# A change to a kernel

A Trainium2 kernel in raw Bass. Each change is traced through the code before it is run; then its result is given, and at the end why.

## The inputs

From the reference program:

~~~python
D_MODEL = 1024
BATCH = 1
SEQ = 2048
DEPTH = 1
CTX_LEN = 256
GRID_W = 64
D_MIX = D_MODEL
HEAD_DIM = 64
D_POOL = D_MIX // 4
D_RWKV = (D_MIX - D_POOL) // 2
D_HGRN = D_MIX - D_POOL - D_RWKV
POOL_WINDOWS = (2, 4, 8, 16)
N_POOL_GROUPS = len(POOL_WINDOWS)
POOL_GROUP = D_POOL // N_POOL_GROUPS
H_RWKV = D_RWKV // HEAD_DIM
H_HGRN = D_HGRN // HEAD_DIM
LORA_W = 64
LORA_A = 64
N_DIR = 2
HGRN_CHUNK = 32
D_RWKV_IN = 3 * D_RWKV + N_DIR * (LORA_W + LORA_A)
D_IN = D_POOL + D_RWKV_IN + 2 * D_HGRN + N_DIR * D_HGRN + D_MIX
ALPHA = float((2 * DEPTH) ** 0.25)
BETA = float((8 * DEPTH) ** -0.25)
LN_EPS = 1e-5
GN_EPS = 64e-5
RMS_EPS = 1e-6
DEPTH_2 = 2
INNER = D_MODEL
A_WIDTH = INNER // 2
B_WIDTH = INNER - A_WIDTH
B_HEADS = B_WIDTH // HEAD_DIM
B_KV_HEADS = B_HEADS // 4
KV_WIDTH = B_KV_HEADS * HEAD_DIM
CONV_WIDTH = 31
Q_BLOCK = 128
ROPE_THETA = 10000.0
C_WIDTH = INNER // 2
C_GROUPS = 4
C_GROUP_DIM = C_WIDTH // C_GROUPS
D_WIDTH = INNER - C_WIDTH
NA_ROWS = 8
def setup_inputs(seed=0):
    out = dict(first_inputs(seed))
    for name, value in second_inputs(seed + 1).items():
        if name != "x":
            out[name + "_2"] = value
    return out
def setup_inputs(seed=0):
    import zlib
    import numpy as np
    out = dict(_drawn_inputs(seed))
    spreads = {}
    factors = {'ctx': 3.826,
     'c_ctx': 3.764,
     'mod_b': 3.835,
     'pool_scale': 4.452,
     'rwkv_w_up': 3.406,
     'rwkv_a0': 8.0,
     'rwkv_gn_g': 7.727,
     'rwkv_gn_b': 8.0,
     'hgrn_norm_g': 7.279,
     'ln_b': 2.872,
     'ctx_2': 4.484,
     'ab_b_ada_2': 8.0,
     'ab_norm_g_2': 8.0,
     'ab_conv_b_2': 8.0,
     'ab_ln_g_2': 8.0,
     'ab_ln_b_2': 8.0,
     'ab_q_norm_g_2': 8.0,
     'ab_k_norm_g_2': 8.0,
     'cd_b_ada_2': 8.0,
     'cd_norm_g_2': 6.981,
     'cd_rpb_2': 8.0}
    for name, (base, spread) in spreads.items():
        noise = np.random.default_rng([zlib.crc32(name.encode()), seed]).standard_normal(out[name].shape)
        drawn = base * np.exp(spread * noise) if base else spread * noise
        out[name] = jnp.asarray(drawn.astype(out[name].dtype))
    for name, factor in factors.items():
        out[name] = (out[name] * factor).astype(out[name].dtype)
    return out
~~~

## The kernel

This version passes the check below. Parts that the changes do not touch are left out, as marked.

~~~python
from contextlib import ExitStack
import numpy as np
import concourse.bass as bass
from concourse import mybir
from concourse.alu_op_type import AluOpType as ALU
F32 = mybir.dt.float32
F32R = mybir.dt.float32r
ACT = mybir.ActivationFunctionType
AX = mybir.AxisListType.X
ds = bass.ds
P = 128
D = 1024
KT = D // P
SEQ = 2048
CTX = 256
T = SEQ + CTX
NT = 512
# ... lines 18 to 26 left out
    def sb(self, name, shape, dt=F32):
        return self.ctx.enter_context(self.nc.sbuf_tensor(f"{self.name}_{name}", list(shape), dt))
    def banks(self, n):
        return [self.ctx.enter_context(self.nc.psum_tensor(f"{self.name}_bank{i}", [P, NT], F32)) for i in range(n)]
    def sem(self, name):
        self.all_sems.append(self.nc.alloc_semaphore(f"{self.name}_{name}"))
        return self.all_sems[-1]
    def sems(self, name, n):
        return [self.sem(f"{name}{i}") for i in range(n)]
class Chain:
    def __init__(self, eng, sem):
        self.eng, self.sem, self.done, self.base, self.n = eng, sem, 0, 0, 0
    def body(self, i, per):
        self.per, self.base, self.n = per, self.done + i * per, 0
    def end(self, count):
        assert self.n == self.per, (self.n, self.per)
        self.done += count * self.per
        self.base, self.n = self.done, 0
# ... lines 45 to 58 left out
        ps = s.banks(2)
        cond_in, act_ready = s.sem("cond_in"), s.sem("act_ready")
        w_full, w_free = s.sems("w_full", 2), s.sems("w_free", 2)
        o_full, o_out = s.sems("o_full", 2), s.sems("o_out", 2)
# ... lines 63 to 108 left out
def split_high(eng, high, x):
    return eng.tensor_copy(high, x)
def split_low(eng, low, x, high):
    return eng.tensor_tensor(low, x, high.bitcast(F32), ALU.subtract)
def split_product(nc, out, lhs, rhs, start, stop):
    nc.tensor.matmul(out, lhs[0], rhs[0], start=start, stop=False)
    nc.tensor.matmul(out, lhs[0], rhs[1], start=False, stop=False)
    return nc.tensor.matmul(out, lhs[1], rhs[0], start=False, stop=stop)
def norm_project(nc, name, x_lat, x_ctx, mod, gain, w, out, groups, ident, eps):
# ... lines 118 to 120 left out
    with ExitStack() as ctx:
        s = Scope(nc, ctx, name)
        hT = [s.sb(f"hT_{part}", [P, KT, T], F32R) for part in ("high", "low")]
        with ExitStack() as ctx1:
# ... lines 125 to 132 left out
            ag = [s1.sb(f"ag{u}", [P, 2]) for u in range(2)]
            va = [s1.sb(f"va{u}", [P, 1]) for u in range(2)]
            sd = [s1.sb(f"sd{u}", [P, 1]) for u in range(2)]
            hf = [s1.sb(f"h{u}", [P, KT, P]) for u in range(2)]
            ps = s1.banks(4)
            split, high_ready, pool_turn = s1.sems("split", 2), s1.sems("high_ready", 2), s1.sem("pool_turn")
            aggr_turn = s1.sem("aggr_turn")
            const_in, fac_ready, chain = s1.sem("const_in"), s1.sem("fac_ready"), s1.sem("chain")
            x_full, xn_full = s1.sems("x_full", 2), s1.sems("xn_full", 2)
            var_ready, sd_ready = s1.sems("var_ready", 2), s1.sems("sd_ready", 2)
            tr_full, lo_free, hi_free = s1.sems("tr_full", 4), s1.sems("lo_free", 2), s1.sems("hi_free", 2)
            NCONST = 5 if gain is None else 6
            with nc.Block() as block:
# ... lines 146 to 175 left out
                def _(act):
                    act.wait_ge(const_in, 16 * NCONST)
                    act.wait_ge(fac_ready, 1)
                    for _, r, t0, rounds, before in SPANS:
                        with act.Fori(0, rounds) as i:
                            for u in range(2):
                                act.wait_ge(var_ready[u], i + before + 1)
                                nc.scalar.activation(sd[u][:], va[u][:], ACT.Sqrt).then_inc(sd_ready[u], 1)
                                act.wait_ge(tr_full[2 * u + 1], i + before + 1)
                                act.wait_ge(split[u], i + before)
                                for j in range(4):
                                    k = 4 + j
                                    e = nc.scalar.activation(hf[u][:, k, :],
                                                             ps[2 * u + 1][:, j * P:(j + 1) * P], ACT.Identity,
                                                             bias=mv[:, r, 0, k:k + 1], scale=fac[:, r, k:k + 1])
                                e.then_inc(hi_free[u], 1)
                @block.gpsimd
                def _(pool):
                    for _, _, t0, rounds, before in SPANS:
                        with pool.Fori(0, rounds) as i:
                            for u in range(2):
# ... lines 197 to 199 left out
                                pool.sem_inc(pool_turn, 1)
                                split_high(nc.gpsimd, hT[0][:, :, to], hf[u][:]).then_inc(high_ready[u], 1)
                                pool.wait_ge(high_ready[u], i + before + 1)
                                split_low(nc.gpsimd, hT[1][:, :, to], hf[u][:], hT[0][:, :, to]).then_inc(split[u], 1)
                @block.vector
                def _(dve):
                    link = Chain(dve, chain)
                    dve.wait_ge(const_in, 16 * NCONST)
                    if gain is None:
                        nc.vector.tensor_scalar(fac[:], mv[:, :, 1, :], 1.0, None, ALU.add).then_inc(fac_ready, 1)
# ... lines 210 to 215 left out
                    for _, r, t0, rounds, before in SPANS:
                        with dve.Fori(0, rounds) as i:
                            link.body(i, 6 if gain is None else 8)
                            for u in range(2):
                                dve.wait_ge(x_full[u], (i + before + 1) * 16)
# ... lines 221 to 223 left out
                                dve.sem_inc(aggr_turn, 1)
                                link(nc.vector.bn_aggr(ag[u][:], st[u][:]))
                                if gain is None:
                                    nc.vector.tensor_scalar(va[u][:], ag[u][:, 1:2], eps, None, ALU.add).then_inc(var_ready[u], 1)
                                else:
                                    link(nc.vector.scalar_tensor_tensor(va[u][:], ag[u][:, 0:1], ag[u][:, 0:1], ag[u][:, 1:2],
                                                                        ALU.mult, ALU.add))
                                    nc.vector.tensor_scalar(va[u][:], va[u][:], eps, None, ALU.add).then_inc(var_ready[u], 1)
                                dve.wait_ge(sd_ready[u], i + before + 1)
# ... lines 233 to 247 left out
        w_sb = [s.sb(f"w{u}", [P, KT, P]) for u in range(2)]
        w_part = [[s.sb(f"w{u}_{part}", [P, KT, P], F32R) for part in ("high", "low")] for u in range(2)]
        high_ready, w_split, w_used, pool_turn = s.sems("w_high_ready", 2), s.sems("w_split", 2), s.sems("w_used", 2), s.sem("pool_turn")
        o = [s.sb(f"o{u}", [P, T]) for u in range(2)]
        ps = s.banks(5)
        w_full, o_out = s.sems("w_full", 2), s.sems("o_out", 2)
        b_full, b_free = s.sems("b_full", 5), s.sems("b_free", 5)
        wv = w.rearrange("(k p) n -> p k n", p=P)
        def chunks(with_ctx):
            return list(enumerate(CHUNKS if with_ctx else CHUNKS[:-1]))
        def spans():
            by_slot, tiles, with_c = [0, 0], 0, 0
# ... lines 260 to 269 left out
        with nc.Block() as block:
            @block.sync
            def _(sp):
                for m0, slots, rounds, _, before, _, _ in spans():
                    with sp.Fori(0, rounds) as i:
                        for u in range(slots):
                            sp.wait_ge(w_split[u], i + before[u])
                            sp.dma_start(w_sb[u][:], wv[:, :, ds((i * slots + u + m0) * P, P)]).then_inc(w_full[u], 16)
            @block.gpsimd
            def _(pool):
                for _, slots, rounds, _, before, _, _ in spans():
                    with pool.Fori(0, rounds) as i:
                        for u in range(slots):
                            pool.wait_ge(w_full[u], (i + before[u] + 1) * 16)
                            pool.wait_ge(w_used[u], i + before[u])
                            pool.sem_inc(pool_turn, 1)
                            split_high(nc.gpsimd, w_part[u][0][:], w_sb[u][:]).then_inc(high_ready[u], 1)
                            pool.wait_ge(high_ready[u], i + before[u] + 1)
                            split_low(nc.gpsimd, w_part[u][1][:], w_sb[u][:], w_part[u][0][:]).then_inc(w_split[u], 1)
            @block.tensor
            def _(pe):
                for _, slots, rounds, with_ctx, before, tb, cb in spans():
                    with pe.Fori(0, rounds) as i:
                        for u in range(slots):
                            pe.wait_ge(w_split[u], i + before[u] + 1)
                            for c, (t0, n) in chunks(with_ctx):
                                pe.wait_ge(b_free[c], i * slots + u + (cb if c == 4 else tb))
                                for k in range(KT):
                                    mm = split_product(nc, ps[c][:, 0:n], [a[:, k, :] for a in w_part[u]], [a[:, k, t0:t0 + n] for a in hT],
                                                       k == 0, k == KT - 1)
                                mm.then_inc(b_full[c], 1)
                            pe.wait_ge(b_full[c], i * slots + u + 1 + (cb if c == 4 else tb))
                            pe.sem_inc(w_used[u], 1)
            def copy_out(eng, copy, i, u, slots, with_ctx, tb, cb, mine):
                for c, (t0, n) in chunks(with_ctx):
                    if c in mine:
                        eng.wait_ge(b_full[c], i * slots + u + 1 + (cb if c == 4 else tb))
                        copy(o[u][:, t0:t0 + n], ps[c][:, 0:n]).then_inc(b_free[c], 1)
            @block.vector
            def _(dve):
                for _, slots, rounds, with_ctx, before, tb, cb in spans():
                    with dve.Fori(0, rounds) as i:
                        for u in range(slots):
                            dve.wait_ge(o_out[u], (i + before[u]) * 16)
                            copy_out(dve, nc.vector.tensor_copy, i, u, slots, with_ctx, tb, cb, (0, 2, 4))
            @block.scalar
            def _(act):
                for m0, slots, rounds, with_ctx, before, tb, cb in spans():
                    with act.Fori(0, rounds) as i:
                        for u in range(slots):
                            act.wait_ge(o_out[u], (i + before[u]) * 16)
                            copy_out(act, nc.scalar.copy, i, u, slots, with_ctx, tb, cb, (1, 3))
                            for c, _ in chunks(with_ctx):
                                act.wait_ge(b_free[c], i * slots + u + 1 + (cb if c == 4 else tb))
                            width = T if with_ctx else SEQ
# ... lines 325 to 342 stand in the diff
        o = [s.sb(f"o{u}", [P, D]) for u in range(2)]
        st = [s.sb(f"st{u}", [P, 2, 6]) for u in range(2)]
        ag = [s.sb(f"ag{u}", [P, 2]) for u in range(2)]
# ... lines 346 to 485 stand in the diff
    WP = W + 2 * POOL_PAD
    with ExitStack() as ctx:
        s = Scope(nc, ctx, "pool")
        u = [s.sb(f"u{t}", [P, ROWS, WP]) for t in range(2)]
        a1, a2, a4, a8 = (s.sb(f"a{k}", [P, ROWS, WP]) for k in (1, 2, 4, 8))
        pooled = [s.sb(f"pooled{t}", [P, ROWS, W]) for t in range(2)]
        cnt = s.sb("cnt", [P, 2, W])
        wd = s.sb("wd", [P, 2, P])
        sc = s.sb("sc", [P, 2])
        o = [s.sb(f"o{t}", [P, SEQ]) for t in range(2)]
        ps = s.banks(4)
        zeroed, const_in, u_in = s.sem("zeroed"), s.sem("const_in"), s.sem("u_in")
        chain, pooled_ready, prod, scaled, stored = (s.sem(n) for n in ("chain", "pooled_ready", "prod", "scaled", "stored"))
        with nc.Block() as block:
            @block.sync
            def _(sp):
# ... lines 502 to 510 left out
                for t in range(2):
                    sp.wait_ge(scaled, 4 * (t + 1))
                    sp.dma_start(yT[t * P:(t + 1) * P, 0:SEQ], o[t][:]).then_inc(stored, 16)
                sp.wait_ge(stored, 32)
            @block.vector
            def _(dve):
                link = Chain(dve, chain)
# ... lines 518 to 521 left out
                for t in range(2):
                    for dst, src, lo, hi, r in ((a1, u[t], 1, WP, (-1, 0)), (a2, a1, 2, WP - 1, (-1, 1)),
                                                (a4, a2, 4, WP - 3, (-2, 2)), (a8, a4, 8, WP - 7, (-4, 4))):
                        if t == 0 and dst in (a4, a8):
                            continue
                        link(nc.vector.tensor_tensor(dst[:, :, lo:hi], src[:, :, lo + r[0]:hi + r[0]],
                                                     src[:, :, lo + r[1]:hi + r[1]], ALU.add))
                    for h, sums in enumerate(((a1, a2), (a4, a8))[t]):
                        q = slice(h * HD, (h + 1) * HD)
# ... lines 531 to 535 left out
            def _(pe):
                for t in range(2):
                    pe.wait_ge(pooled_ready, t + 1)
                    for c in range(4):
                        if t:
                            pe.wait_ge(scaled, c + 1)
                        nc.tensor.matmul(ps[c][:], wd[:, t, :], pooled[t][:, c * 8:(c + 1) * 8, :].rearrange("p r w -> p (r w)"),
                                         start=True, stop=True).then_inc(prod, 1)
            @block.scalar
            def _(act):
                for t in range(2):
                    for c in range(4):
                        act.wait_ge(prod, 4 * t + c + 1)
                        nc.scalar.activation(o[t][:, c * NT:(c + 1) * NT], ps[c][:], ACT.Copy, scale=sc[:, t:t + 1]).then_inc(scaled, 1)
D_R = 384
MT_R = D_R // P
# ... lines 552 to 558 left out
def rwkv_inputs(nc, PT, row0, shift, w0, w_up, a0, a_up, k_k, k_a, r_k, head_ones, seg, R, E, bonusT):
# ... lines 560 to 562 left out
    with ExitStack() as ctx:
# ... lines 564 to 567 left out
        al, be, ka, rh = (s.sb(n, [P, T]) for n in ("al", "be", "ka", "rh"))
# ... lines 569 to 573 left out
        eps_col = s.sb("eps", [P, 1])
        ho, sgm = s.sb("ho", [P, P]), s.sb("sgm", [P, 2, T])
        ps = s.banks(8)
        const_in, raw_in, raw_used = s.sem("const_in"), s.sems("raw_in", 2), s.sems("raw_used", 2)
        chain, achain = s.sem("chain"), s.sem("achain")
# ... lines 579 to 591 left out
        with nc.Block() as block:
            @block.sync
            def _(sp):
                def col(dst, src):
                    sp.dma_start(dst, src, allow_slow_non_contiguous=True).then_inc(const_in, 16)
# ... lines 597 to 616 left out
            def _(pool):
# ... lines 618 to 620 left out
                for m in range(MT_R):
                    for d in range(2):
# ... lines 623 to 628 left out
                        pool.sem_inc(dir_used, 1)
# ... lines 630 to 635 left out
            def _(dve):
# ... lines 637 to 658 left out
                for m in range(MT_R):
# ... lines 660 to 668 left out
                    for d in range(2):
# ... lines 670 to 689 left out
                        wv = w[:, :].rearrange("p (c t) -> p c t", t=P)[:, :, at]
# ... lines 691 to 788 left out
        x_in, x_used = s.sems("x_in", MT_R), s.sems("x_used", MT_R)
# ... lines 790 to 984 left out
        chain, achain = s.sem("chain"), s.sem("achain")
# ... lines 986 to 1223 left out
        chain = s.sem("chain")
# ... lines 1225 to 1374 left out
        ps = s.banks(8)
        const_in, pads, g_in, u_in, gated, sig = (s.sem(n) for n in ("const_in", "pads", "g_in", "u_in", "gated", "sig"))
        dg_ready, tap_prod, tap_out, chain, conv_done = (s.sem(n) for n in ("dg_ready", "tap_prod", "tap_out", "chain", "conv_done"))
# ... lines 1378 to 1546 left out
        const_in, chain = s.sem("const_in"), s.sem("chain")
# ... lines 1548 to 1551 left out
        o_full, o_norm, ot_out = s.sem("o_full"), s.sem("o_norm"), s.sem("ot_out")
# ... lines 1553 to 1571 left out
                def body(kv, h, pair, u):
                    qk.load(sp, h, QK[ds(h * HD, HD), :], QK[ds(kv * HD + NH * HD, HD), :])
                    sp.wait_ge(in_used[u], pair)
                    sp.dma_start(vt[u][:], VT[ds(kv * HD, HD), :]).then_inc(in_full[u], 16)
# ... lines 1576 to 1616 left out
                def body(kv, h, pair, u):
                    pe.wait_ge(in_full[u], (pair + 1) * 16)
                    for g, tiles in enumerate(VG):
                        b, n = grp(h, g)
                        pe.wait_ge(t_free[b], n)
                        pe.sem_inc(turn_, 1)
                        for j, kt in enumerate(tiles):
                            tr = nc.tensor.transpose(tb[b][:, j * HD:(j + 1) * HD], vt[u][:, kt * P:(kt + 1) * P], idn[0:HD, 0:HD])
                        tr.then_inc(t_full[b], 1)
                    pe.wait_ge(qk.ready[u], pair + 1)
                    for c in range(5):
                        score(h, u, 0, c)
                    pe.wait_ge(v_ready, (h + 1) * len(VG))
                    for t in range(QT):
                        step(h, u, t)
                    b, n = grp(h, NGRP - 1)
                    pe.wait_ge(t_free[b], n)
                    last(h, QT - 1, b).then_inc(t_full[b], 1)
# ... lines 1635 to 1673 left out
                def body(kv, h, pair, u):
                    nonlocal y_before
                    y_before = pair * 16
                    link.base, link.n = h * (4 * QT), 0
                    for c in range(5):
                        top(h, 0, c)
                    for t in range(QT):
                        if t:
                            normalise(h, t - 1)
                        for g in groups(t):
                            if t + 1 < QT and (g == 4 or t + 1 < NQL):
                                top(h, t + 1, g)
                            if g in BY_DVE:
                                take(h, t, g, u)
                    normalise(h, QT - 1)
                    b, n = grp(h, NGRP - 1)
                    dve.wait_ge(t_full[b], n + 1)
                    store(h, QT - 1, u, b)
                    dve.sem_inc(t_free[b], 1)
                    assert link.n == 4 * QT, link.n
                    dve.sem_inc(in_used[u], 1)
# ... lines 1695 to 1724 left out
                def body(kv, h, pair, u):
                    for g, tiles in enumerate(VG):
                        b, n = grp(h, g)
                        act.wait_ge(t_full[b], n + 1)
                        nc.scalar.copy(v[:, tiles[0]:tiles[-1] + 1, :].rearrange("p a b -> p (a b)"), tb[b][:, 0:len(tiles) * HD]).then_inc(v_ready, 1)
                        act.wait_ge(v_ready, h * len(VG) + g + 1)
                        act.sem_inc(t_free[b], 1)
                    for t in range(QT):
                        step(h, t)
                    act.wait_ge(ot_out, (h + 1) * QT)
                    act.dma_start(yT[ds(h * HD + row0, HD), :], y[u][:]).then_inc(y_out[u], 16)
# ... lines 1736 to 1754 left out
        ps = s.banks(8)
        const_in, f_in, cw_prod, cw_ready = (s.sem(n) for n in ("const_in", "f_in", "cw_prod", "cw_ready"))
        fin, f_used = s.sems("fin", 2), s.sem("f_used")
        ab_prod, ab_dve, ab_act, chain, folded = (s.sem(n) for n in ("ab_prod", "ab_dve", "ab_act", "chain", "folded"))
# ... lines 1759 to 1845 left out
def neighbours(nc, QKV, rpb, one_hot, ident, yT, row0):
# ... lines 1847 to 1857 left out
    with ExitStack() as ctx:
# ... lines 1859 to 1920 left out
        chain, zeroed = s.sem("chain"), s.sem("zeroed")
# ... lines 1922 to 1925 left out
        o_full, o_norm, ot_out = s.sem("o_full"), s.sem("o_norm"), s.sem("ot_out")
        y_out, turn_ = s.sems("y_out", 2), s.sem("turn")
        def tiles(j):
            lo, rows, _, _ = window(j)
# ... lines 1930 to 1938 left out
        with nc.Block() as block:
            @block.sync
            def _(sp):
                def body(h, pair, u):
                    sp.wait_ge(in_used[u], pair)
                    sp.dma_start(q[u][0:HD, :], QKV[ds(h * HD, HD), 0:SEQ]).then_inc(in_full[u], 16)
                    sp.dma_start(k[u][0:HD, :], QKV[ds(h * HD + NH * HD, HD), :]).then_inc(in_full[u], 16)
                    sp.dma_start(vt[u][:], QKV[ds(h * HD + 2 * NH * HD, HD), :]).then_inc(in_full[u], 16)
                heads(sp, body)
            @block.tensor
            def _(pe):
                def scores(h, u, j):
                    x = j % 2
                    lo, rows, _, _ = window(j)
# ... lines 1953 to 1964 left out
                def step(h, u, j):
# ... lines 1966 to 1985 left out
                    m.then_inc(o_full, 1)
                pe.wait_ge(zeroed, 4)
                def body(h, pair, u):
                    pe.wait_ge(in_full[u], (pair + 1) * 48)
                    for g, tl in enumerate(VG):
                        b, n = grp(h, g)
                        pe.wait_ge(t_free[b], n)
                        pe.sem_inc(turn_, 1)
                        for i, kt in enumerate(tl):
                            tr = nc.tensor.transpose(tb[b][:, i * HD:(i + 1) * HD], vt[u][:, kt * P:(kt + 1) * P], idn[0:HD, 0:HD])
                        tr.then_inc(t_full[b], 1)
                    for j in range(3):
                        scores(h, u, j)
                    pe.wait_ge(v_ready, (h + 1) * len(VG))
                    for j in range(QT):
                        step(h, u, j)
                    b, n = grp(h, NGRP - 1)
                    pe.wait_ge(t_free[b], n)
                    last(h, QT - 2, b, 0)
                    last(h, QT - 1, b, 1).then_inc(t_full[b], 1)
                heads(pe, body)
            @block.vector
            def _(dve):
                link = Chain(dve, chain)
                def weights(h, j):
                    x = j % 2
                    lo, rows, d0, inner = window(j)
# ... lines 2013 to 2029 left out
                def normalise(h, j):
# ... lines 2031 to 2033 left out
                    dve.wait_ge(o_full, h * QT + j + 1)
                    nc.vector.tensor_scalar(o[x][:], ob[:, 0:HD], rs[x][:], None, ALU.mult).then_inc(o_norm, 1)
                def take(h, j):
# ... lines 2037 to 2041 left out
                    dve.sem_inc(t_free[b], 1)
                def body(h, pair, u):
                    link.base, link.n = h * (5 * QT), 0
                    weights(h, 0)
                    weights(h, 1)
                    for j in range(QT):
                        if j + 2 < QT:
                            weights(h, j + 2)
                        if j:
                            normalise(h, j - 1)
                        take(h, j)
                    normalise(h, QT - 1)
                    assert link.n == 5 * QT, link.n
                heads(dve, body)
            @block.scalar
            def _(act):
                def exps(h, j):
                    x = j % 2
                    lo, rows, _, _ = window(j)
# ... lines 2061 to 2066 left out
                def store(h, j, u, b, c):
                    if j == 0:
                        act.wait_ge(y_out[u], y_before)
                    nc.scalar.copy(y[u][:, j * P:(j + 1) * P], tb[b][0:HD, c * P:(c + 1) * P]).then_inc(ot_out, 1)
                    act.wait_ge(ot_out, h * QT + j + 1)
                def take(h, j, u):
# ... lines 2073 to 2087 left out
                    act.sem_inc(t_free[b], 1)
                y_before = 0
                def body(h, pair, u):
                    nonlocal y_before
                    y_before = pair * 16
                    for g, tl in enumerate(VG):
                        b, n = grp(h, g)
                        act.wait_ge(t_full[b], n + 1)
                        nc.scalar.copy(v[:, tl[0]:tl[-1] + 1, :].rearrange("p a b -> p (a b)"), tb[b][:, 0:len(tl) * HD]).then_inc(v_ready, 1)
                        act.wait_ge(v_ready, h * len(VG) + g + 1)
                        act.sem_inc(t_free[b], 1)
                    exps(h, 0)
                    exps(h, 1)
                    for j in range(QT):
                        take(h, j, u)
                        if j + 2 < QT:
                            exps(h, j + 2)
                    b, n = grp(h, NGRP - 1)
                    act.wait_ge(t_full[b], n + 1)
                    store(h, QT - 2, u, b, 0)
                    store(h, QT - 1, u, b, 1)
                    act.sem_inc(t_free[b], 1)
                    act.sem_inc(in_used[u], 1)
                heads(act, body)
            @block.gpsimd
            def _(pool):
# ... lines 2114 to 2116 left out
                def body(h, pair, u):
                    pool.wait_ge(ot_out, (h + 1) * QT)
                    pool.dma_start(yT[ds(h * HD + row0, HD), 0:SEQ], y[u][:]).then_inc(y_out[u], 16)
                heads(pool, body)
                for u in range(2):
                    pool.wait_ge(y_out[u], 16 * NH // 2)
def program(nc, a, out):
    def scratch(name, shape):
        return nc.dram_tensor(name, list(shape), F32).ap()
    mods = [scratch(f"mod{i}", (2, 3 * D)) for i in range(3)]
    pT1, pT2, pT3 = scratch("pT1", (33 * P, T)), scratch("pT2", (22 * P, T)), scratch("pT3", (24 * P, T))
    y1, y2, y3 = (scratch(f"y{i}", (D, T)) for i in range(3))
    R, E = scratch("rwkv_chunks", (CH, MT_R, 2, P, 5, P)), scratch("rwkv_ends", (P, 6, CH))
    bonus, YR, YH = scratch("bonus", (D_R, SEQ)), scratch("y_rwkv", (2, D_R, SEQ)), scratch("y_hgrn", (2, D_R, SEQ))
    x1, x2, c2, qk = scratch("x1", (SEQ, D)), scratch("x2", (SEQ, D)), scratch("c2", (CTX, D)), scratch("qk", (5 * P, T))
    modulation(nc, [(a["c"], a["c_ctx"], a["mod_w"][0], a["mod_b"][0], mods[0]),
                    (a["c_2"], a["c_ctx_2"], a["ab_w_ada_2"][0], a["ab_b_ada_2"][0], mods[1]),
                    (a["c_2"], a["c_ctx_2"], a["cd_w_ada_2"][0], a["cd_b_ada_2"][0], mods[2])])
    norm_project(nc, "p1", a["x"][0], a["ctx"][0], mods[0], None, a["w_in"][0], pT1,
                 [(0, 2, False), (2, 11, True), (13, 3, False), (16, 9, True), (25, 8, False)], a["ident"], 1e-5)
    pool_branch(nc, pT1, a["pool_w"][0], a["pool_scale"][0], a["inv_count"], y1)
    rwkv_inputs(nc, pT1, 2 * P, *[a[n][0] for n in ("rwkv_shift", "rwkv_w0", "rwkv_w_up", "rwkv_a0", "rwkv_a_up", "rwkv_k_k",
                                                    "rwkv_k_a", "rwkv_r_k")], a["head_ones"], a["seg"], R, E, bonus)
    rwkv_scan(nc, R, E, a["masks"], a["levels"], a["ident"], YR)
    hgrn(nc, pT1, 13 * P, 16 * P, 19 * P, a["seg"], a["hgrn_masks"], a["ident"], YH)
    items = []
    for m in range(MT_R):
        r = slice(m * P, (m + 1) * P)
        items.append(dict(w=SEQ, a=YR[0, r, :], b=YR[1, r, :], center=1, eps=64e-5, gain=a["rwkv_gn_g"][0, r],
                          bias=a["rwkv_gn_b"][0, r], plus=bonus[r, :], rotate=0, out=y1[(2 + m) * P:(3 + m) * P, 0:SEQ]))
# ... lines 2147 to 2154 stand in the diff
    for cols, rotate in ((slice(0, SEQ), 1), (slice(SEQ, T), 0)):
        for t in range(5):
            items.append(dict(w=cols.stop - cols.start, a=pT2[(8 + t) * P:(9 + t) * P, cols], b=None, center=0, eps=1e-6,
                              gain=a["ab_q_norm_g_2" if t < 4 else "ab_k_norm_g_2"][0], bias=None, plus=None, rotate=rotate,
                              out=qk[t * P:(t + 1) * P, cols]))
# ... lines 2160 to 2174 stand in the diff
    ones = np.kron(np.eye(2), np.ones((HD, HD))).astype(f)
    c["head_ones"], c["head_mean"] = ones, ones / HD
    c["head_gather"], c["head_spread"] = np.zeros((P, 4, P), f), np.zeros((P, 4, P), f)
    for j in range(4):
        for h in range(2):
            c["head_gather"][h * HD:(h + 1) * HD, j, 32 * j + h] = 1 / HD
            c["head_spread"][32 * j + h, j, h * HD:(h + 1) * HD] = 1
    t = np.arange(HD)
    c["inv_count"] = np.zeros((P, 2, HD), f)
    for g, win in enumerate((2, 4, 8, 16)):
        left = win // 2
        n = np.minimum(t + win - 1 - left, HD - 1) + 1 - np.maximum(t - left, 0)
# ... lines 2187 to 2189 left out
    c["seg"] = np.broadcast_to(m, (P, 2, T)).copy()
# ... lines 2191 to 2201 left out
    c["levels"] = lv.copy()
# ... lines 2203 to 2215 left out
    for r in range(4):
        a = 2 * np.pi * ((m * (4 * np.arange(512)[None] + r)) % SEQ) / SEQ
        for j, v in enumerate((np.cos(a), -np.sin(a))):
# ... lines 2219 to 2226 left out
_INS = ["x", "c", "ctx", "c_ctx", "mod_w", "mod_b", "w_in", "rwkv_shift", "pool_w", "pool_scale", "rwkv_w0", "rwkv_w_up",
        "rwkv_a0", "rwkv_a_up", "rwkv_k_k", "rwkv_k_a", "rwkv_r_k", "rwkv_gn_g", "rwkv_gn_b", "hgrn_norm_g", "w_out", "ln_g",
        "ln_b", "c_2", "ctx_2", "c_ctx_2", "ab_w_ada_2", "ab_b_ada_2", "ab_norm_g_2", "ab_w_in_2", "ab_conv_w_2",
        "ab_conv_b_2", "ab_ln_g_2", "ab_ln_b_2", "ab_q_norm_g_2", "ab_k_norm_g_2", "ab_w_out_2", "cd_w_ada_2", "cd_b_ada_2",
# ... lines 2231 to 2246 left out
~~~

## The check

Each version is built for the chip and then run in the instruction-level simulator with its race detector on. The run must end, and the outputs must be finite and agree with the reference within bounds. A version can fail by a data race, a semaphore race, a deadlock, NaN or inf, wrong values, a read of memory that it has not written, or a refusal by the build. The simulator fills memory that was never written with NaN and refuses most reads of bytes that still belong to an earlier tile.

## Change 1, to the kernel above

~~~diff
--- before.py
+++ after.py
@@ -325,18 +325,19 @@
                             act.dma_start(out[ds((i * slots + u + m0) * P, P), 0:width], o[u][:, 0:width]).then_inc(o_out[u], 16)
                 for u in range(2):
                     act.wait_ge(o_out[u], 16 * ends[u])
-def out_project(nc, name, yT, zT, w, x_in, gate, kind, gain, bias, out, tiles, token0):
+def out_project(nc, name, yT, zT, w, parts, kind, gain, bias):
     a = ALPHA if kind == "ln" else 1.0
+    tiles = [(x_in, n, out, token0 + n * P, g) for g, (x_in, _, out, count, token0) in enumerate(parts) for n in range(count)]
+    N = len(tiles)
     with ExitStack() as ctx:
         s = Scope(nc, ctx, name)
-        w_sb = [s.sb(f"w{u}", [P, D]) for u in range(2)]
+        w_sb = s.sb("w", [P, KT, D])
         w_part = [s.sb(f"w_{part}", [P, KT, D], F32R) for part in ("high", "low")]
         m_part = [[s.sb(f"m{u}_{part}", [P, KT, P], F32R) for part in ("high", "low")] for u in range(2)]
-        w_full, w_high, w_split = s.sems("w_full", 2), s.sem("w_high"), s.sems("w_split", 2)
-        m_high, m_split, pool_turn = s.sems("m_high", 2), s.sems("m_split", 2), s.sem("pool_turn")
-        gate_r, gain_r, bias_r = s.sb("gate", [P, D]), s.sb("gain", [P, D]), s.sb("bias", [P, D])
-        y = [s.sb(f"y{u}", [P, KT, P]) for u in range(2)]
-        z = [s.sb(f"z{u}", [P, KT, P]) for u in range(2)]
+        gate_r = [s.sb(f"gate{g}", [P, D]) for g in range(len(parts))]
+        gain_r, bias_r = s.sb("gain", [P, D]), s.sb("bias", [P, D])
+        y = [s.sb(f"y{u}", [P, KT, P]) for u in range(3)]
+        z = [s.sb(f"z{u}", [P, KT, P]) for u in range(3)]
         m = [s.sb(f"m{u}", [P, KT, P]) for u in range(2)]
         x = [s.sb(f"x{u}", [P, D]) for u in range(2)]
         r = [s.sb(f"r{u}", [P, D]) for u in range(2)]
@@ -346,140 +347,154 @@
         va = [s.sb(f"va{u}", [P, 1]) for u in range(2)]
         sd = [s.sb(f"sd{u}", [P, 1]) for u in range(2)]
         ps = s.banks(4)
-        w_in, chain, aggr_turn = s.sem("w_in"), s.sem("chain"), s.sem("aggr_turn")
-        yz_full, x_full = s.sems("yz_full", 2), s.sems("x_full", 2)
-        silu_ready, mix_ready = s.sems("silu_ready", 2), s.sems("mix_ready", 2)
-        y_full, res_ready = s.sems("y_full", 2), s.sems("res_ready", 2)
-        var_ready, sd_ready = s.sems("var_ready", 2), s.sems("sd_ready", 2)
-        o_full, o_out = s.sems("o_full", 2), s.sems("o_out", 2)
-        rows = [gate] + ([gain] if kind != "plain" else []) + ([bias] if kind == "ln" else [])
-        yv, zv = yT.rearrange("(k p) t -> p k t", p=P), zT.rearrange("(k p) t -> p k t", p=P)
+        w_full, w_high, w_split = s.sem("w_full"), s.sem("w_high"), s.sem("w_split")
+        m_high, m_split, pool_turn = s.sem("m_high"), s.sem("m_split"), s.sem("pool_turn")
+        rows_in, chain, aggr_turn = s.sem("rows_in"), s.sem("chain"), s.sem("aggr_turn")
+        yz_full, x_full = s.sems("yz_full", 3), s.sems("x_full", 2)
+        silu_ready, mix_ready = s.sem("silu_ready"), s.sem("mix_ready")
+        y_full, res_ready = s.sem("y_full"), s.sem("res_ready")
+        var_ready, sd_ready = s.sem("var_ready"), s.sem("sd_ready")
+        o_full, o_out = s.sem("o_full"), s.sems("o_out", 2)
+        rows = [(gate, gate_r[g]) for g, (_, gate, _, _, _) in enumerate(parts)]
+        rows += [(gain, gain_r)] * (kind != "plain") + [(bias, bias_r)] * (kind == "ln")
+        yv, zv, wv = (v.rearrange("(k p) t -> p k t", p=P) for v in (yT, zT, w))
         eps = 1e-5 if kind == "ln" else 1e-6
-        rounds = tiles // 2
         with nc.Block() as block:
             @block.sync
             def _(sp):
-                for row, dst in zip(rows, (gate_r, gain_r, bias_r)):
-                    sp.dma_start(dst[:], row.partition_broadcast(P)).then_inc(w_in, 16)
+                def load_yz(t):
+                    cols = slice(tiles[t][3], tiles[t][3] + P)
+                    if t >= 3:
+                        sp.wait_ge(mix_ready, t - 2)
+                    sp.dma_start(z[t % 3][:], zv[:, :, cols]).then_inc(yz_full[t % 3], 16)
+                    sp.dma_start(y[t % 3][:], yv[:, :, cols]).then_inc(yz_full[t % 3], 16)
+                def load_x(t):
+                    if t >= 2:
+                        sp.wait_ge(res_ready, t - 1)
+                    sp.dma_start(x[t % 2][:], tiles[t][0][tiles[t][1] * P:(tiles[t][1] + 1) * P, :]).then_inc(x_full[t % 2], 16)
+                load_yz(0)
                 for k in range(KT):
-                    if k >= 2:
-                        sp.wait_ge(w_split[k % 2], k // 2)
-                    sp.dma_start(w_sb[k % 2][:], w[k * P:(k + 1) * P, :]).then_inc(w_full[k % 2], 16)
-                with sp.Fori(0, rounds) as i:
-                    for u in range(2):
-                        cols = ds((i * 2 + u) * P + token0, P)
-                        sp.wait_ge(mix_ready[u], i)
-                        sp.dma_start(y[u][:], yv[:, :, cols]).then_inc(yz_full[u], 16)
-                        sp.dma_start(z[u][:], zv[:, :, cols]).then_inc(yz_full[u], 16)
-                        sp.wait_ge(res_ready[u], i)
-                        sp.dma_start(x[u][:], x_in[ds((i * 2 + u) * P, P), :]).then_inc(x_full[u], 16)
+                    sp.dma_start(w_sb[:, k, :], wv[:, k, :]).then_inc(w_full, 16)
+                    if k == 3:
+                        load_yz(1)
+                for row, dst in rows:
+                    sp.dma_start(dst[:], row.partition_broadcast(P)).then_inc(rows_in, 16)
+                load_x(0)
+                load_yz(2)
+                load_x(1)
+                for t in range(N):
+                    if t + 3 < N:
+                        load_yz(t + 3)
+                    if t + 2 < N:
+                        load_x(t + 2)
             @block.scalar
             def _(act):
-                def silu(i, u):
-                    act.wait_ge(yz_full[u], (i + 1) * 32)
-                    nc.scalar.activation(z[u][:], z[u][:], ACT.Silu).then_inc(silu_ready[u], 1)
-                def tail(i, u):
+                def silu(t):
+                    act.wait_ge(yz_full[t % 3], (t // 3 + 1) * 32)
+                    nc.scalar.activation(z[t % 3][:], z[t % 3][:], ACT.Silu).then_inc(silu_ready, 1)
+                silu(0)
+                for k in range(KT):
+                    act.wait_ge(w_full, (k + 1) * 16)
+                    nc.scalar.copy(w_part[0][:, k, :], w_sb[:, k, :]).then_inc(w_high, 1)
+                    if k == 3:
+                        silu(1)
+                silu(2)
+                for t in range(N):
+                    if t + 3 < N:
+                        silu(t + 3)
                     if kind != "plain":
-                        act.wait_ge(var_ready[u], i + 1)
-                        nc.scalar.activation(sd[u][:], va[u][:], ACT.Sqrt).then_inc(sd_ready[u], 1)
-                    act.wait_ge(o_full[u], i + 1)
-                    act.dma_start(out[ds((i * 2 + u) * P, P), :], o[u][:]).then_inc(o_out[u], 16)
-                for k in range(KT):
-                    act.wait_ge(w_full[k % 2], (k // 2 + 1) * 16)
-                    nc.scalar.copy(w_part[0][:, k, :], w_sb[k % 2][:]).then_inc(w_high, 1)
-                silu(0, 0)
-                silu(0, 1)
-                if rounds > 1:
-                    with act.Fori(0, rounds - 1) as i:
-                        for u in range(2):
-                            silu(i + 1, u)
-                            tail(i, u)
-                tail(rounds - 1, 0)
-                tail(rounds - 1, 1)
+                        act.wait_ge(var_ready, t + 1)
+                        nc.scalar.activation(sd[t % 2][:], va[t % 2][:], ACT.Sqrt).then_inc(sd_ready, 1)
+                    act.wait_ge(o_full, t + 1)
+                    act.dma_start(tiles[t][2][tiles[t][1] * P:(tiles[t][1] + 1) * P, :], o[t % 2][:]).then_inc(o_out[t % 2], 16)
                 for u in range(2):
-                    act.wait_ge(o_out[u], 16 * rounds)
+                    act.wait_ge(o_out[u], 16 * len(range(u, N, 2)))
             @block.tensor
             def _(pe):
+                def products(u, k):
+                    for h in range(2):
+                        mm = split_product(nc, ps[2 * u + h][:], [a[:, k, :] for a in m_part[u]],
+                                           [a[:, k, h * NT:(h + 1) * NT] for a in w_part], k == 0, k == KT - 1)
+                    return mm
                 for u in range(2):
-                    pe.wait_ge(w_split[u], KT // 2)
-                with pe.Fori(0, rounds) as i:
+                    pe.wait_ge(m_split, u + 1)
+                    for k in range(KT):
+                        if u == 0:
+                            pe.wait_ge(w_split, k + 1)
+                        mm = products(u, k)
+                    mm.then_inc(y_full, 1)
+                with pe.Fori(0, N // 2 - 1) as i:
                     for u in range(2):
-                        pe.wait_ge(m_split[u], i + 1)
-                        pe.wait_ge(res_ready[u], i)
-                        for h in range(2):
-                            for k in range(KT):
-                                mm = split_product(nc, ps[2 * u + h][:], [a[:, k, :] for a in m_part[u]],
-                                                   [a[:, k, h * NT:(h + 1) * NT] for a in w_part], k == 0, k == KT - 1)
-                        mm.then_inc(y_full[u], 1)
+                        pe.wait_ge(m_split, i * 2 + u + 3)
+                        pe.wait_ge(res_ready, i * 2 + u + 1)
+                        for k in range(KT):
+                            mm = products(u, k)
+                        mm.then_inc(y_full, 1)
             @block.gpsimd
             def _(pool):
-                with pool.Fori(0, rounds) as i:
-                    for u in range(2):
-                        pool.wait_ge(mix_ready[u], i + 1)
-                        pool.wait_ge(y_full[u], i)
-                        pool.sem_inc(pool_turn, 1)
-                        split_high(nc.gpsimd, m_part[u][0][:], m[u][:]).then_inc(m_high[u], 1)
-                        pool.wait_ge(m_high[u], i + 1)
-                        split_low(nc.gpsimd, m_part[u][1][:], m[u][:], m_part[u][0][:]).then_inc(m_split[u], 1)
+                for t in range(N):
+                    u = t % 2
+                    pool.wait_ge(mix_ready, t + 1)
+                    if t >= 2:
+                        pool.wait_ge(y_full, t - 1)
+                    pool.sem_inc(pool_turn, 1)
+                    split_high(nc.gpsimd, m_part[u][0][:], m[u][:]).then_inc(m_high, 1)
+                    pool.wait_ge(m_high, t + 1)
+                    split_low(nc.gpsimd, m_part[u][1][:], m[u][:], m_part[u][0][:]).then_inc(m_split, 1)
             @block.vector
             def _(dve):
                 link = Chain(dve, chain)
-                dve.wait_ge(w_in, 16 * len(rows))
-                def mix(i, u):
-                    dve.wait_ge(silu_ready[u], i + 1)
-                    dve.wait_ge(m_split[u], i)
-                    nc.vector.tensor_tensor(m[u][:], y[u][:], z[u][:], ALU.mult).then_inc(mix_ready[u], 1)
-                def finish(i, u):
-                    dve.wait_ge(y_full[u], i + 1)
-                    dve.wait_ge(x_full[u], (i + 1) * 16)
+                def mix(t):
+                    dve.wait_ge(silu_ready, t + 1)
+                    if t >= 2:
+                        dve.wait_ge(m_split, t - 1)
+                    nc.vector.tensor_tensor(m[t % 2][:], y[t % 3][:], z[t % 3][:], ALU.mult).then_inc(mix_ready, 1)
+                def finish(t):
+                    u, gate = t % 2, gate_r[tiles[t][4]]
+                    dve.wait_ge(y_full, t + 1)
+                    dve.wait_ge(x_full[u], (t // 2 + 1) * 16)
                     for h in range(2):
                         c = slice(h * NT, (h + 1) * NT)
-                        g = nc.vector.tensor_tensor(r[u][:, c], ps[2 * u + h][:], gate_r[:, c], ALU.mult)
+                        g = nc.vector.tensor_tensor(r[u][:, c], ps[2 * u + h][:], gate[:, c], ALU.mult)
                     link(g)
-                    dve.wait_ge(o_out[u], i * 16)
+                    if t >= 2:
+                        dve.wait_ge(o_out[u], t // 2 * 16)
                     dst = o if kind == "plain" else r
                     res = nc.vector.scalar_tensor_tensor(dst[u][:], x[u][:], a, r[u][:], ALU.mult, ALU.add)
-                    res.then_inc(res_ready[u], 1)
+                    res.then_inc(res_ready, 1)
+                    dve.wait_ge(res_ready, t + 1)
                     if kind == "plain":
-                        dve.wait_ge(res_ready[u], i + 1)
-                        dve.sem_inc(o_full[u], 1)
+                        dve.sem_inc(o_full, 1)
                         return
-                    dve.wait_ge(res_ready[u], i + 1)
                     for h in range(2):
                         b = nc.vector.bn_stats(st[u][:, h, :], r[u][:, h * NT:(h + 1) * NT])
                     link(b)
                     dve.sem_inc(aggr_turn, 1)
                     link(nc.vector.bn_aggr(ag[u][:], st[u][:]))
-                    if kind == "ln":
-                        link(nc.vector.tensor_copy(va[u][:], ag[u][:, 1:2]))
-                    else:
+                    if kind == "rms":
                         link(nc.vector.scalar_tensor_tensor(va[u][:], ag[u][:, 0:1], ag[u][:, 0:1], ag[u][:, 1:2],
                                                             ALU.mult, ALU.add))
-                    nc.vector.tensor_scalar(va[u][:], va[u][:], eps, None, ALU.add).then_inc(var_ready[u], 1)
-                    dve.wait_ge(sd_ready[u], i + 1)
+                        nc.vector.tensor_scalar(va[u][:], va[u][:], eps, None, ALU.add).then_inc(var_ready, 1)
+                    else:
+                        nc.vector.tensor_scalar(va[u][:], ag[u][:, 1:2], eps, None, ALU.add).then_inc(var_ready, 1)
+                    dve.wait_ge(sd_ready, t + 1)
                     link(nc.vector.reciprocal(sd[u][:], sd[u][:]))
                     if kind == "ln":
                         link(nc.vector.tensor_scalar(r[u][:], r[u][:], ag[u][:, 0:1], sd[u][:], ALU.subtract, ALU.mult))
                         link(nc.vector.tensor_tensor(r[u][:], r[u][:], gain_r[:], ALU.mult))
-                        nc.vector.tensor_tensor(o[u][:], r[u][:], bias_r[:], ALU.add).then_inc(o_full[u], 1)
+                        nc.vector.tensor_tensor(o[u][:], r[u][:], bias_r[:], ALU.add).then_inc(o_full, 1)
                     else:
-                        link(nc.vector.tensor_scalar(r[u][:], r[u][:], sd[u][:], None, ALU.mult))
-                        nc.vector.tensor_tensor(o[u][:], r[u][:], gain_r[:], ALU.mult).then_inc(o_full[u], 1)
-                steps = {"plain": 1, "ln": 7, "rms": 6}[kind]
+                        nc.vector.scalar_tensor_tensor(o[u][:], r[u][:], sd[u][:], gain_r[:], ALU.mult, ALU.mult).then_inc(o_full, 1)
+                mix(0)
                 for k in range(KT):
                     dve.wait_ge(w_high, k + 1)
-                    split_low(nc.vector, w_part[1][:, k, :], w_sb[k % 2][:], w_part[0][:, k, :]).then_inc(w_split[k % 2], 1)
-                mix(0, 0)
-                mix(0, 1)
-                if rounds > 1:
-                    with dve.Fori(0, rounds - 1) as i:
-                        link.body(i, 2 * steps)
-                        for u in range(2):
-                            mix(i + 1, u)
-                            finish(i, u)
-                    link.end(rounds - 1)
-                finish(rounds - 1, 0)
-                finish(rounds - 1, 1)
+                    split_low(nc.vector, w_part[1][:, k, :], w_sb[:, k, :], w_part[0][:, k, :]).then_inc(w_split, 1)
+                mix(1)
+                dve.wait_ge(rows_in, 16 * len(rows))
+                for t in range(N):
+                    if t + 2 < N:
+                        mix(t + 2)
+                    finish(t)
 POOL_CH, POOL_PAD = 256, 8
 def pool_branch(nc, PT, w, scale, inv_count, yT):
     ROWS, W = SEQ // HD, HD
@@ -2147,8 +2162,8 @@
         items.append(dict(w=SEQ, a=YH[0, r, :], b=YH[1, r, :], center=0, eps=1e-6, gain=a["hgrn_norm_g"][0, r],
                           bias=None, plus=None, rotate=0, out=y1[(5 + m) * P:(6 + m) * P, 0:SEQ]))
     head_norm(nc, "hn", items, a["head_mean"], a["head_gather"], a["head_spread"])
-    out_project(nc, "o1", y1, pT1[25 * P:33 * P, :], a["w_out"][0], a["x"][0], mods[0][0, 2 * D:3 * D], "ln", a["ln_g"][0],
-                a["ln_b"][0], x1, SEQ // P, 0)
+    out_project(nc, "o1", y1, pT1[25 * P:33 * P, :], a["w_out"][0], [(a["x"][0], mods[0][0, 2 * D:3 * D], x1, SEQ // P, 0)], "ln",
+                a["ln_g"][0], a["ln_b"][0])
     norm_project(nc, "p2", x1, a["ctx_2"][0], mods[1], a["ab_norm_g_2"][0], a["ab_w_in_2"][0], pT2, [(0, 22, True)], a["ident"], 1e-6)
     conformer(nc, pT2, a["ab_conv_w_2"][0], a["ab_conv_b_2"][0], a["ab_ln_g_2"][0], a["ab_ln_b_2"][0], a["ident"], a["mean_512"], y2)
     items = []
@@ -2160,15 +2175,14 @@
     head_norm(nc, "qk", items, a["head_mean"], a["head_gather"], a["head_spread"], (a["rope_cos"], a["rope_sin"], a["rope_swap"]))
     attention(nc, qk, pT2[13 * P:14 * P, :], a["ident"], y2, 512)
     gates = mods[1]
-    out_project(nc, "o2", y2, pT2[14 * P:22 * P, :], a["ab_w_out_2"][0], x1, gates[0, 2 * D:3 * D], "plain", None, None, x2, SEQ // P, 0)
-    out_project(nc, "o3", y2, pT2[14 * P:22 * P, :], a["ab_w_out_2"][0], a["ctx_2"][0], gates[1, 2 * D:3 * D], "plain", None, None,
-                c2, CTX // P, SEQ)
+    out_project(nc, "o2", y2, pT2[14 * P:22 * P, :], a["ab_w_out_2"][0],
+                [(x1, gates[0, 2 * D:3 * D], x2, SEQ // P, 0), (a["ctx_2"][0], gates[1, 2 * D:3 * D], c2, CTX // P, SEQ)], "plain", None, None)
     norm_project(nc, "p3", x2, c2, mods[2], a["cd_norm_g_2"][0], a["cd_w_in_2"][0], pT3,
                  [(0, 8, False), (8, 8, True), (16, 8, False)], a["ident"], 1e-6)
     fourier(nc, pT3, a["cd_w_fourier_2"][0], a["dft_c"], a["dft_l"], y3)
     neighbours(nc, pT3[4 * P:16 * P, :], a["cd_rpb_2"][0], a["one_hot"], a["ident"], y3, 512)
-    out_project(nc, "o4", y3, pT3[16 * P:24 * P, :], a["cd_w_out_2"][0], x2, mods[2][0, 2 * D:3 * D], "rms", a["final_norm_g_2"], None,
-                out[0], SEQ // P, 0)
+    out_project(nc, "o4", y3, pT3[16 * P:24 * P, :], a["cd_w_out_2"][0], [(x2, mods[2][0, 2 * D:3 * D], out[0], SEQ // P, 0)], "rms",
+                a["final_norm_g_2"], None)
 def constants():
     f = np.float32
     c = {"ident": np.eye(P, dtype=f), "mean_512": np.full((P, P), 1 / 512, f)}
~~~

### Trace

1. The hunks, in order.
- Signature: `parts` replaces the single input, gate and output. `tiles` lists (x_in, n, out, column, g), so N = 16 for o1 and o4 and N = 18 for o2, which absorbs o3.
- Buffers: `w_sb` becomes one [P, KT, D] tile. `gate_r` becomes a list. `y` and `z` go from two slots to three.
- Semaphores: `w_full`, `w_split`, `m_high`, `m_split`, `silu_ready`, `mix_ready`, `y_full`, `res_ready`, `var_ready`, `sd_ready` and `o_full` become single. `yz_full` has three, while `x_full` and `o_out` keep two. `rows_in` replaces `w_in`.
- sync: static loads ordered yz(0), w 0..3, yz(1), w 4..7, rows, x(0), yz(2), x(1), then the loop.
- scalar: `silu`, the high weight split, Sqrt and the stores.
- tensor: the first two tiles run k-outer as weights arrive, then a Fori of N//2-1 trips.
- gpsimd and vector: static loops; the rms tail is fused into one instruction and the ln variance copy is dropped.
- `program`: the four call sites.

2. Space. In KiB per partition: w 32, w_part 64, m_part 16, gates at most 8, gain and bias 8, y 12, z 12, m 8, x 8, r 8, o 8. The sum is 184 plus small tiles, well under about 208. `ps` stays at four banks.

3. yz slots. `load_yz(t)` for t >= 3 waits `mix_ready` >= t-2, so load 3 needs mix(0) finished, and mix(0) is the last reader of slot 0. Each load adds 32 to `yz_full[t % 3]`, and `silu` waits `(t // 3 + 1) * 32`: 32 for t = 0, 64 for t = 3, 192 for t = 15. Could the two DMAs on one semaphore confuse the wait? It asks for the full total of both, and the next load's increments begin only after mix has followed silu. The counts are sound.

4. Weights, writer side. The sync queue runs
`sp.dma_start(w_sb[:, k, :], wv[:, k, :]).then_inc(w_full, 16)`
for k = 0..7. The removed lines were `if k >= 2: sp.wait_ge(w_split[k % 2], k // 2)` with `w_full[k % 2]`. They kept at most one weight DMA in flight per semaphore, since slot k % 2 was reissued only after its previous load had been consumed. The new loop has no wait between the eight issues, and `load_yz(1)` has none either because t < 3. All eight DMAs can therefore be in flight, all adding to one `w_full`.

5. Weights, reader side. ScalarE runs `act.wait_ge(w_full, (k + 1) * 16)` and then `nc.scalar.copy(w_part[0][:, k, :], w_sb[:, k, :])`. Does 16 at k = 0 mean that chunk 0 has landed? The Trainium skill's DMA page says that a DMA's 16 increments come from engines that finish independently, and that when two in-flight DMAs share a semaphore, the later one's early increments can fill the count while the earlier is still partly stale. It also says completion is not FIFO per issuing engine. With chunks 0 and 1 in flight, 16 can be reached as, say, 12 from chunk 0 and 4 from chunk 1. At k = 3 the wait for 64 can be met with increments of chunk 4 and later. Only k = 7, at 128, demands every increment. Thus seven of the eight waits can be met by different increments, and the copy's read of `w_sb[:, k, :]` is not ordered after its writer. Nothing else guards it: the other waits there, in silu(0) and silu(1) on `yz_full[0]` and `yz_full[1]`, are for loads issued ahead of the chunk or come after its copy. The fault stands on the printed lines.

6. `rows_in`: two to four DMAs share it, but vector waits once for `16 * len(rows)`, the full sum. With the two gates of o2 that is 32. This closes.

7. x slots. `load_x(t)` for t >= 2 waits `res_ready` >= t-1, which is the residual of tile t-2, the last reader of x[t % 2]. finish waits `(t // 2 + 1) * 16` on its own slot, so one DMA is in flight per semaphore. Outputs behave alike: finish(2) waits `o_out[0]` >= 16 before overwriting o[0] or r[0].

8. PE. The first two tiles need `m_split` >= u+1 and, for u = 0, `w_split` >= k+1. Fori trip i = 0, u = 0 is tile 2: `m_split` >= 3 and `res_ready` >= 1, which releases banks 0 and 1. The last trip for N = 16, i = 6, u = 1, is tile 15 with `m_split` >= 16 and `res_ready` >= 14. Interleaving h inside k opens groups in two different banks, so `start` on one does not clear the other's bits. Fine.

9. GpSimd and vector. The pool split for t >= 2 waits `y_full` >= t-1, the matmul that read m_part[u]. mix(t) waits `m_split` >= t-1, releasing m[t % 2]. The shared semaphores here each have one engine incrementing in tile order, so their totals name the tile.

10. finish tails. For ln, `va` is written from `ag` after the linked bn_aggr. The fused rms `scalar_tensor_tensor` reads sd after the linked reciprocal. ACT overwrites sd[u] two tiles later, after `o_full` of this tile. All operands are SBUF fp32 on VectorE.

11. Cycle hunt. At t = 0 ACT waits in silu(3), which needs load_yz(3), which needs mix(0), already run before the weight loop. At loop trip t, sync's `load_x(t + 2)` needs the residual of t, which depends on tiles already loaded. The last trips skip loads past N. No cycle appears.

12. Weighing. Slots, banks, counts and space close. One place does not: `w_full` carries eight concurrent DMAs with partial-sum waits. That race is structural, on the first weight chunk of o1, and a race detector should report the wait that mixed increments can satisfy. The accompanying unordered read of `w_sb` could be named a data race instead, but the root is the semaphore. The forecast is a semaphore race.

Verdict before the run: it fails with a semaphore race (chance of passing: 7 in 100).

### Result

The version failed with a semaphore race.

~~~text
SemaphoreRace: Activation (I-10483) waits for semaphore $100 o1_w_full >= 16, which can be met by SP (I-10394) (incremented it to 16) and also by SP (I-10403) (incremented it to 128): on hardware the wait may pass after either.
~~~

## Trying a fix

Steps 4, 5 and 12 found it: Activation (I-10483) is the k = 0 wait on `o1_w_full` for 16, and the SP increment to 128 (I-10403) is the eighth load's. Each in-flight chunk needs its own semaphore; the eight unthrottled loads can then stay.

~~~diff
--- before.py
+++ after.py
@@ -348,5 +348,5 @@
         sd = [s.sb(f"sd{u}", [P, 1]) for u in range(2)]
         ps = s.banks(4)
-        w_full, w_high, w_split = s.sem("w_full"), s.sem("w_high"), s.sem("w_split")
+        w_full, w_high, w_split = s.sems("w_full", KT), s.sem("w_high"), s.sem("w_split")
         m_high, m_split, pool_turn = s.sem("m_high"), s.sem("m_split"), s.sem("pool_turn")
         rows_in, chain, aggr_turn = s.sem("rows_in"), s.sem("chain"), s.sem("aggr_turn")
@@ -375,5 +375,5 @@
                 load_yz(0)
                 for k in range(KT):
-                    sp.dma_start(w_sb[:, k, :], wv[:, k, :]).then_inc(w_full, 16)
+                    sp.dma_start(w_sb[:, k, :], wv[:, k, :]).then_inc(w_full[k], 16)
                     if k == 3:
                         load_yz(1)
@@ -395,5 +395,5 @@
                 silu(0)
                 for k in range(KT):
-                    act.wait_ge(w_full, (k + 1) * 16)
+                    act.wait_ge(w_full[k], 16)
                     nc.scalar.copy(w_part[0][:, k, :], w_sb[:, k, :]).then_inc(w_high, 1)
                     if k == 3:
~~~

Each `w_full[k]` receives one DMA's 16 increments, so its wait orders chunk k before the copy, and `w_high` carries that order to VectorE. Seven added semaphores make 30 in `out_project`, against 33 before the change; SBUF is unchanged. `yz_full` and `rows_in` wait for full totals, and `x_full` has one load in flight. The remaining risk is a second fault hidden in the shared compute semaphores or the fused tails; the recount finds none, so passing is likely. Chance of passing: 86 in 100.

The patched version passed the check.

The run confirms that one semaphore per weight chunk removes the race and that no second fault shows in the simulator; the patched version was not run on a chip. The patch cures the fault: each wait now asks for the whole count of its own load. All eight unpaced loads stay, and of the change only the single `w_full` is given up. The price is seven semaphores, 30 in all as forecast.

## Why change 1 failed

The rule is in the Trainium skill, the page on DMA: one DMA's increments come from engines that finish independently, so loads in flight together need a semaphore each, or a single wait for their full total. Before the change, `sp.wait_ge(w_split[k % 2], k // 2)` with a semaphore per slot kept one load in flight on each.

On a chip the copy could read stale weights (not run).

The trace in hindsight. The forecast of the trace was right, and step 5 decided it. Step 6 is false at "two to four DMAs share it": ln has three rows, rms two, and plain with two parts two, so never four; its wait for the full sum still holds. Step 7 is false at "before overwriting o[0] or r[0]": the gate product writes `r[u][:, c]` ahead of `dve.wait_ge(o_out[u], t // 2 * 16)`; only `o` is guarded, which is enough, since the stores read `o` alone. The patched version keeps the lines for `yz_full`, `rows_in`, the slots and the order of waits, and its pass bears out in the simulator what the trace says of them.

To carry over. When a change removes the wait that paced DMA loads, check whether several can be in flight on one semaphore; a wait for less than the full total then names no particular load.
